# A change to a kernel

A Trainium2 kernel in Tile. Each change is traced through the code before it is run; then its result is given, and at the end why.

## The inputs

From the reference program:

~~~python
D_MODEL = 2048
BATCH = 1
SEQ = 256
DEPTH = 1
N_HEADS = 8
HEAD_DIM = 128
V_HEAD_DIM = 2 * HEAD_DIM
QK_WIDTH = N_HEADS * 2 * HEAD_DIM
ATTN_WIDTH = N_HEADS * V_HEAD_DIM
ROPE_THETA = 10000.0
Q_BLOCK = 128
SUBLN_EPS = 1e-5
LAMBDA_STD = 0.1
CONV_CH = D_MODEL
CONV_WIDTH = 31
LN_EPS = 1e-5
D_FF = 4 * D_MODEL
NORM_EPS = 1e-6
NEG_INF = -1e30
IN_WIDTH = 2 * QK_WIDTH + ATTN_WIDTH + 2 * CONV_CH + 2 * D_MODEL
SPLITS = (QK_WIDTH, 2 * QK_WIDTH, 2 * QK_WIDTH + ATTN_WIDTH,
          2 * QK_WIDTH + ATTN_WIDTH + 2 * CONV_CH,
          2 * QK_WIDTH + ATTN_WIDTH + 2 * CONV_CH + D_MODEL)
kernel_name = 'hybrid_diffattn_conformer_gated'
_first_inputs = setup_inputs
_narrow_inputs = setup_inputs
~~~

The reference program's inputs, by name, type and shape:

~~~text
x: float32 [1, 256, 2048]
pre_mix_gain: float32 [1, 2048]
w_in: float32 [1, 2048, 14336]
lambda_q1: float32 [1, 128]
lambda_k1: float32 [1, 128]
lambda_q2: float32 [1, 128]
lambda_k2: float32 [1, 128]
subln_gain: float32 [1, 256]
glu_bias: float32 [1, 4096]
dw_kernel: float32 [1, 31, 2048]
dw_bias: float32 [1, 2048]
conv_ln_gain: float32 [1, 2048]
conv_ln_bias: float32 [1, 2048]
w_conv_out: float32 [1, 2048, 2048]
b_conv_out: float32 [1, 2048]
w_out: float32 [1, 2048, 2048]
post_mix_gain: float32 [1, 2048]
pre_ff_gain: float32 [1, 2048]
w_ff1: float32 [1, 2048, 8192]
w_ff2: float32 [1, 8192, 2048]
post_ff_gain: float32 [1, 2048]
~~~

## The kernel

This version passes the check below.

~~~python
import math
from contextlib import ExitStack
import numpy as np
import concourse.bass as bass
import concourse.tile as tile
from concourse import mybir
from concourse.masks import make_identity
from concourse._compat import with_exitstack
F32 = mybir.dt.float32
F32R = mybir.dt.float32r
AF = mybir.ActivationFunctionType
ALU = mybir.AluOpType
AX = mybir.AxisListType
PSUM = bass.MemoryType.PSUM
P = 128
S = 256
NT = S // P
D = 2048
KT = D // P
NH = 8
HD = 128
VD = 256
CW = 31
DFF = 8192
CHUNK = 2048
NB = D // 512
SUBLN_EPS = 1e-5
LN_EPS = 1e-5
NORM_EPS = 1e-6
LAM_INIT = 0.8 - 0.6 * math.exp(0.0)
SCALE = HD ** -0.5
NEG_INF = -1e30
NQ = 4
WBUFS = 3
CONV_LATE = 4000
CHAIN = 400
CHAINS = 2
WARM = 27
AHEAD = 3
LAG = 4
V_PRE, V_GV, V_GG, V_DWB, V_LNG, V_LNB, V_FF, V_DW = 0, 1, 2, 3, 4, 5, 6, 7
NV = V_DW + CW
@with_exitstack
def tile_layer(ctx, tc, x, vecs, lams, rope_t, subln, b_conv, post_mix, post_ff,
               w_q, w_k, w_v, w_cv, w_cg, w_ga, w_gc, w_co, w_o, w_f1, w_f2, out):
    nc = tc.nc
    const = ctx.enter_context(tc.tile_pool(name="const", bufs=1))
    rawp = ctx.enter_context(tc.tile_pool(name="rawp", bufs=3))
    whp = ctx.enter_context(tc.tile_pool(name="whp", bufs=WBUFS))
    wlp = ctx.enter_context(tc.tile_pool(name="wlp", bufs=WBUFS))
    actp = ctx.enter_context(tc.tile_pool(name="actp", bufs=9))
    psm = ctx.enter_context(tc.tile_pool(name="psm", bufs=2, space=PSUM))
    psx = ctx.enter_context(tc.tile_pool(name="psx", bufs=1, space=PSUM))
    order = []
    for ct in range(KT):
        order += [w_cv[ct], w_cg[ct]]
    for g in range(NH // 2):
        for h in (2 * g, 2 * g + 1):
            order += [w_q[2 * h], w_q[2 * h + 1], w_k[2 * h], w_k[2 * h + 1]]
        order += [w_v[g, kc] for kc in range(4)]
    for w in (w_ga, w_gc, w_co, w_o):
        order += [w[n, kc] for n in range(NB) for kc in range(4)]
    order_len_before_ff = len(order)
    for q in range(NQ):
        order += [w_f1[q * KT + ct] for ct in range(KT)]
        order += [w_f2[n, q * 4 + kc] for n in range(NB) for kc in range(4)]
    n_mix = order_len_before_ff
    queue = []
    state = {"next": 0, "live": 0}
    def fill(pinned=False):
        while state["live"] < WBUFS and state["next"] < len(order):
            i = state["next"]
            raw = rawp.tile([P, CHUNK], F32, name="raw")
            wh = whp.tile([P, CHUNK], F32R, name="wh")
            wl = wlp.tile([P, CHUNK], F32R, name="wl")
            pieces = 4 if n_mix <= i < n_mix + 3 else 1
            w = CHUNK // pieces
            for j in range(pieces):
                sl = slice(j * w, (j + 1) * w)
                nc.sync.dma_start(raw[:, sl], order[i][:, sl])
                a = nc.scalar.copy(wh[:, sl], raw[:, sl])
                b = nc.vector.tensor_sub(wl[:, sl], raw[:, sl], wh[:, sl].bitcast(F32))
                if pinned:
                    tc.keep_in_program_order(a)
                    tc.keep_in_program_order(b)
            queue.append((wh, wl))
            state["next"] += 1
            state["live"] += 1
    def take():
        if not queue:
            fill()
        return queue.pop(0)
    def done(refill=True):
        state["live"] -= 1
        if refill:
            fill()
    class Act:
        def __init__(self, pool, name):
            self.tiles = [None] * (KT // 2)
            self.pool, self.name = pool, name
        def pair(self, j):
            if self.tiles[j] is None:
                self.tiles[j] = self.pool.tile([P, 2, 2 * S], F32R, name=self.name)
            return self.tiles[j]
        def hi(self, k, a=0, b=S):
            return self.pair(k // 2)[:, k % 2, a:b]
        def both(self, k):
            return self.pair(k // 2)[:, k % 2]
        def lo(self, k, a=0, b=S):
            return self.pair(k // 2)[:, k % 2, S + a:S + b]
        def put_pair(self, j, src):
            t = self.pair(j)
            nc.scalar.copy(t[:, :, 0:S], src)
            nc.vector.tensor_sub(t[:, :, S:], src, t[:, :, 0:S].bitcast(F32))
        def put(self, k, src):
            nc.scalar.copy(self.hi(k), src)
            nc.vector.tensor_sub(self.lo(k), src, self.hi(k).bitcast(F32))
        def put_gain(self, k, src, gain):
            a = nc.scalar.activation(self.hi(k), src, AF.Copy, scale=gain)
            b = nc.vector.scalar_tensor_tensor(self.lo(k), src, gain, self.hi(k).bitcast(F32),
                                               op0=ALU.mult, op1=ALU.subtract)
            return a, b
    def new_ps():
        return psm.tile([P, 2, 512], F32, name="ps")
    def ws_k(ps, wt, acts, k, pinned=False):
        wh, wl = wt
        sl = slice(k * P, (k + 1) * P)
        a = nc.tensor.matmul(ps, wh[:, sl], acts.both(k), start=(k == 0), stop=False)
        if pinned:
            tc.keep_in_program_order(a)
        b = nc.tensor.matmul(ps[:, S:], wl[:, sl], acts.hi(k), start=False, stop=(k == KT - 1))
        if pinned:
            tc.keep_in_program_order(b)
    def ws_pair(acts, together=False):
        ps = new_ps()
        if together:
            wts = [take(), take()]
            for k in range(KT // 2):
                for j in range(2):
                    ws_k(ps[:, j], wts[j], acts, k)
            for j in range(2):
                for k in range(KT // 2, KT):
                    ws_k(ps[:, j], wts[j], acts, k)
                done()
        else:
            for j in range(2):
                wt = take()
                for k in range(KT):
                    ws_k(ps[:, j], wt, acts, k)
                done()
        return ps
    def ws_sum(dst, ps):
        nc.scalar.copy(dst, ps[:, :, S:])
        nc.vector.tensor_tensor(dst, dst, ps[:, :, 0:S], op=ALU.add)
    def as_part(ps, wt, acts, kc, t):
        wh, wl = wt
        for kk in range(4):
            k = kc * 4 + kk
            sl = slice(kk * 512, (kk + 1) * 512)
            a, b = t * P, (t + 1) * P
            nc.tensor.matmul(ps, acts.hi(k, a, b), wh[:, sl], start=(k == 0), stop=False)
            nc.tensor.matmul(ps, acts.hi(k, a, b), wl[:, sl], start=False, stop=False)
            nc.tensor.matmul(ps, acts.lo(k, a, b), wh[:, sl], start=False, stop=(k == KT - 1))
    def as_block(acts, stagger=False, apart=False):
        ps = new_ps()
        pss = [ps[:, 0], aux_ps()] if apart else [ps[:, t] for t in range(NT)]
        for kc in range(2 if stagger else 4):
            wt = take()
            for t in range(NT):
                as_part(pss[t], wt, acts, kc, t)
            done(refill=not (apart and kc == 3))
        if stagger:
            wts = [take(), take()]
            for t in range(NT):
                for j in range(2):
                    as_part(pss[t], wts[j], acts, 2 + j, t)
            done()
            done()
        return pss
    def rsqrt(dst, src, eps_tile, scale=1.0):
        nc.scalar.activation(dst, src, AF.Sqrt, bias=eps_tile, scale=scale)
        nc.vector.reciprocal(dst, dst)
    XT = ["s0", "s1", "t", "o"]
    xi = [0]
    def aux_ps():
        tag = XT[xi[0] % 4]
        xi[0] += 1
        return psx.tile([P, 512], F32, name="aux", tag=tag)
    pin = tc.keep_in_program_order
    x_r = x.rearrange("(t p) d -> p t d", p=P)
    xst = ExitStack()
    xsp = xst.enter_context(tc.tile_pool(name="xsp", bufs=1))
    x_sb = xsp.tile([P, NT, D], F32, name="x_sb")
    for j in range(4):
        for t in range(NT):
            nc.sync.dma_start(x_sb[:, t, j * 512:(j + 1) * 512], x_r[:, t, j * 512:(j + 1) * 512])
    epsn = const.tile([P, 1], F32, name="epsn")
    nc.vector.memset(epsn, NORM_EPS)
    warm = const.tile([P, 1], F32, name="warm")
    nc.scalar.activation(warm, epsn, AF.Sqrt)
    ident = const.tile([P, P], F32, name="ident")
    make_identity(nc, ident)
    ones = const.tile([P, P], F32, name="ones")
    nc.vector.memset(ones, 1.0)
    epss = const.tile([P, 1], F32, name="epss")
    nc.vector.memset(epss, SUBLN_EPS)
    epsl = const.tile([P, 1], F32, name="epsl")
    nc.vector.memset(epsl, LN_EPS)
    mask = const.tile([P, S], F32, name="mask")
    nc.gpsimd.memset(mask, 0.0)
    nc.gpsimd.affine_select(mask[:, P:S], mask[:, P:S], pattern=[[-1, P]], compare_op=ALU.is_ge,
                            fill=NEG_INF, base=0, channel_multiplier=1)
    for i in range(WARM):
        pin(nc.tensor.matmul(aux_ps()[:, 0:P], ident, ident, start=True, stop=True))
    lead = [(rawp.tile([P, CHUNK], F32, name="raw"), whp.tile([P, CHUNK], F32R, name="wh"),
             wlp.tile([P, CHUNK], F32R, name="wl")) for i in range(3)]
    state["next"] = state["live"] = 3
    def lead_load(i, j):
        sl = slice(j * 512, (j + 1) * 512)
        pin(nc.sync.dma_start(lead[i][0][:, sl], order[i][:, sl]))
    def lead_hi(i, a, b):
        raw, wh, wl = lead[i]
        pin(nc.scalar.copy(wh[:, a:b], raw[:, a:b]))
    def lead_lo(i, a, b, eng):
        raw, wh, wl = lead[i]
        pin(eng.tensor_sub(wl[:, a:b], raw[:, a:b], wh[:, a:b].bitcast(F32)))
    lead_load(0, 0)
    vec = const.tile([P, KT, NV], F32, name="vec")
    pin(nc.sync.dma_start(vec, vecs))
    lead_load(1, 0)
    for j in range(1, 4):
        lead_load(0, j)
        lead_load(1, j)
    for j in range(4):
        lead_load(2, j)
    def vcol(ct, r):
        return vec[:, ct, r:r + 1]
    ss = const.tile([P, NT, 5], F32, name="ss")
    rr = const.tile([P, NT], F32, name="rr")
    xs = xsp.tile([P, NT, D], F32, name="xs")
    for j in range(4):
        for t in range(NT):
            a, b = j * 512, (j + 1) * 512
            if j == 3:
                b = a + 256
            if t == 0 or j == 3:
                sa = slice(b, b + 256) if j == 3 else slice(a, b)
                c = 4 if j == 3 else j
                pin(nc.scalar.activation(xs[:, t, sa], x_sb[:, t, sa], AF.Square, accum_out=ss[:, t, c:c + 1]))
            if t == 1 or j == 3:
                pin(nc.vector.tensor_tensor_reduce(xs[:, t, a:b], x_sb[:, t, a:b], x_sb[:, t, a:b], 1.0, 0.0,
                                                   op0=ALU.mult, op1=ALU.add, accum_out=ss[:, t, j:j + 1]))
    nc.vector.tensor_reduce(rr, ss, axis=AX.X, op=ALU.add)
    rsqrt(rr, rr, epsn, 1.0 / D)
    ua = Act(actp, "act")
    def scale_x(t, a, b):
        pin(nc.vector.tensor_scalar(xs[:, t, a:b], x_sb[:, t, a:b], rr[:, t:t + 1], None, op0=ALU.mult))
    turned = {}
    def turn(k):
        turned[k] = aux_ps()[:, 0:S]
        for t in range(NT):
            pin(nc.tensor.transpose(turned[k][:, t * P:(t + 1) * P], xs[:, t, k * P:(k + 1) * P], ident))
    lead_ps = new_ps()
    def lead_mm(i, k):
        ws_k(lead_ps[:, i], lead[i][1:], ua, k, pinned=True)
    for t in range(NT):
        scale_x(t, 0, P)
    lead_hi(0, 0, 512)
    lead_lo(0, 0, P, nc.vector)
    for t in range(NT):
        scale_x(t, P, 512)
    for k in range(AHEAD):
        turn(k)
    for k in range(KT):
        j, i = divmod(k, 4)
        for ins in ua.put_gain(k, turned[k], vcol(k, V_PRE)):
            pin(ins)
        if i == 0:
            lead_hi(1, j * 512, (j + 1) * 512)
            lead_lo(1, j * 512, (j + 1) * 512, nc.gpsimd)
        if k == 0:
            lead_lo(0, P, 512, nc.vector)
        if i < 2 and j < 3:
            scale_x(i, (j + 1) * 512, (j + 2) * 512)
        if i == 2 and j < 3:
            lead_hi(0, (j + 1) * 512, (j + 2) * 512)
        if i == 3 and j < 3:
            lead_lo(0, (j + 1) * 512, (j + 2) * 512, nc.vector)
        if j == 3:
            lead_hi(2, i * 512, (i + 1) * 512)
            lead_lo(2, i * 512, (i + 1) * 512, nc.gpsimd)
        lead_mm(0, k)
        if k + AHEAD < KT:
            turn(k + AHEAD)
        if k >= LAG:
            lead_mm(1, k - LAG)
    queue.append(lead[2][1:])
    done()
    for k in range(KT - LAG, KT):
        lead_mm(1, k)
    done()
    xst.close()
    rope_sb = const.tile([P, 2, S], F32, name="rope_sb")
    tc.keep_in_program_order(nc.sync.dma_start(rope_sb, rope_t))
    sub8 = const.tile([P, VD], F32, name="sub8")
    tc.keep_in_program_order(nc.sync.dma_start(sub8, subln.partition_broadcast(P)))
    lam_in = const.tile([P, 4, HD], F32, name="lam_in")
    tc.keep_in_program_order(nc.sync.dma_start(lam_in, lams.partition_broadcast(P)))
    mid = ExitStack()
    osb_p = mid.enter_context(tc.tile_pool(name="osb_p", bufs=1))
    o_sb = osb_p.tile([P, NT, D], F32, name="o_sb")
    oss = const.tile([P, NT, NH], F32, name="oss")
    cpool = mid.enter_context(tc.tile_pool(name="cpool", bufs=KT))
    lnp = mid.enter_context(tc.tile_pool(name="lnp", bufs=1))
    tmpp = mid.enter_context(tc.tile_pool(name="tmpp", bufs=2))
    y_all = lnp.tile([P, KT, S], F32, name="y_all")
    acc1 = lnp.tile([P, S], F32, name="acc1")
    acc2 = lnp.tile([P, S], F32, name="acc2")
    order_only = mybir.DependencyInfo(mybir.DependencyClass.NoSync, mybir.DependencyReason.DATA)
    tails = []
    def conv(ct, c):
        y = y_all[:, ct]
        with tc.high_priority(offset=-CONV_LATE):
            first = nc.vector.tensor_scalar(y, c[:, 0:S], vcol(ct, V_DW), vcol(ct, V_DWB), op0=ALU.mult, op1=ALU.add)
            if ct >= CHAINS:
                tc.add_manual_dep(first.ins, tails[ct - CHAINS].name, order_only, reason="few filters at a time")
            for j in range(1, CW):
                i = nc.vector.scalar_tensor_tensor(y, c[:, j:j + S], vcol(ct, V_DW + j), y, op0=ALU.mult, op1=ALU.add)
            tails.append(i.ins)
            if ct == 0:
                nc.vector.tensor_copy(acc1, y)
            else:
                nc.vector.tensor_tensor(acc1, acc1, y, op=ALU.add)
    for ct in range(KT):
        ps = ws_pair(ua) if ct else lead_ps
        z = tmpp.tile([P, 2, S], F32, name="z")
        ws_sum(z, ps)
        nc.scalar.activation(z[:, 1], z[:, 1], AF.Sigmoid, bias=vcol(ct, V_GG))
        c = cpool.tile([P, CW - 1 + S], F32, name="c")
        nc.gpsimd.memset(c[:, 0:CW - 1], 0.0)
        nc.vector.scalar_tensor_tensor(c[:, CW - 1:], z[:, 0], vcol(ct, V_GV), z[:, 1], op0=ALU.add, op1=ALU.mult)
        conv(ct, c)
    att = ExitStack()
    qkp = att.enter_context(tc.tile_pool(name="qkp", bufs=2))
    atp = att.enter_context(tc.tile_pool(name="atp", bufs=2))
    lam_s = const.tile([P, 4], F32, name="lam_s")
    lam_p = tmpp.tile([P, S], F32, name="sq").rearrange("p (a d) -> p a d", a=2)
    nc.vector.tensor_tensor(lam_p, lam_in[:, 0:4:2], lam_in[:, 1:4:2], op=ALU.mult)
    nc.vector.tensor_reduce(lam_s[:, 0:2], lam_p, axis=AX.X, op=ALU.add)
    tc.keep_in_program_order(nc.scalar.activation(lam_s[:, 0:2], lam_s[:, 0:2], AF.Exp))
    nc.vector.tensor_tensor(lam_s[:, 2:3], lam_s[:, 1:2], lam_s[:, 0:1], op=ALU.subtract)
    nlam = const.tile([P, 1], F32, name="nlam")
    nc.vector.tensor_scalar(nlam, lam_s[:, 2:3], -LAM_INIT, None, op0=ALU.add)
    nc.vector.tensor_scalar(sub8, sub8, 1.0 - LAM_INIT, None, op0=ALU.mult)
    def rope(dst):
        ps = ws_pair(ua)
        z = tmpp.tile([P, 2, S], F32, name="z")
        ws_sum(z, ps)
        sw = atp.tile([P, 2, S], F32, name="sw", bufs=1)
        nc.scalar.copy(sw[0:64], z[64:128])
        nc.scalar.copy(sw[64:128], z[0:64])
        nc.vector.tensor_tensor(z, z, rope_sb[:, 0:1].to_broadcast([P, 2, S]), op=ALU.mult)
        nc.vector.tensor_tensor(sw, sw, rope_sb[:, 1:2].to_broadcast([P, 2, S]), op=ALU.mult)
        nc.vector.tensor_tensor(dst, z, sw, op=ALU.add)
    def attend(h, qT, kT, v, vo):
        s0 = psx.tile([P, 512], F32, name="s0", tag="s0")
        s1 = psx.tile([P, 512], F32, name="s1", tag="s1")
        pr = atp.tile([P, 2, 3 * P], F32, name="pr")
        mx = atp.tile([P, 4], F32, name="mx")
        sm = atp.tile([P, 4], F32, name="sm")
        for m in range(2):
            a0 = s0[:, m * P:(m + 1) * P]
            a1 = s1[:, m * S:(m + 1) * S]
            nc.tensor.matmul(a0, qT[:, m, 0:P], kT[:, m, 0:P], start=True, stop=True)
            nc.tensor.matmul(a1, qT[:, m, P:S], kT[:, m, :], start=True, stop=True)
            nc.vector.tensor_tensor_reduce(pr[:, m, 0:P], a0, mask[:, P:S], 1.0, NEG_INF,
                                           op0=ALU.add, op1=ALU.max, accum_out=mx[:, 2 * m:2 * m + 1])
            nc.vector.tensor_tensor_reduce(pr[:, m, P:3 * P], a1, mask, 1.0, NEG_INF,
                                           op0=ALU.add, op1=ALU.max, accum_out=mx[:, 2 * m + 1:2 * m + 2])
        nc.vector.tensor_scalar(mx, mx, -SCALE, None, op0=ALU.mult)
        for m in range(2):
            for q, sl in ((0, slice(0, P)), (1, slice(P, 3 * P))):
                c = 2 * m + q
                nc.scalar.activation(pr[:, m, sl], pr[:, m, sl], AF.Exp, scale=SCALE, bias=mx[:, c:c + 1],
                                     accum_out=sm[:, c:c + 1])
        nc.vector.reciprocal(sm, sm)
        nc.vector.tensor_scalar(sm[:, 2:4], sm[:, 2:4], nlam, None, op0=ALU.mult)
        aa = atp.tile([P, 3 * P], F32, name="aa")
        for q, sl in ((0, slice(0, P)), (1, slice(P, 3 * P))):
            nc.scalar.activation(pr[:, 1, sl], pr[:, 1, sl], AF.Copy, scale=sm[:, 2 + q:3 + q])
            nc.vector.scalar_tensor_tensor(aa[:, sl], pr[:, 0, sl], sm[:, q:q + 1], pr[:, 1, sl],
                                           op0=ALU.mult, op1=ALU.add)
        pt = psx.tile([P, 512], F32, name="pt", tag="t")[:, 0:3 * P]
        for i in range(3):
            nc.tensor.transpose(pt[:, i * P:(i + 1) * P], aa[:, i * P:(i + 1) * P], ident)
        aT = atp.tile([P, 3 * P], F32, name="aT")
        nc.scalar.copy(aT, pt)
        po = psx.tile([P, 512], F32, name="po", tag="o").rearrange("p (t e) -> p t e", t=NT)
        nc.tensor.matmul(po[:, 0], aT[:, 0:P], v[:, 0, vo:vo + VD], start=True, stop=True)
        nc.tensor.matmul(po[:, 1], aT[:, P:2 * P], v[:, 0, vo:vo + VD], start=True, stop=False)
        nc.tensor.matmul(po[:, 1], aT[:, 2 * P:3 * P], v[:, 1, vo:vo + VD], start=False, stop=True)
        for t in range(NT):
            sq = tmpp.tile([P, VD], F32, name="sq")
            nc.scalar.activation(sq, po[:, t], AF.Square, scale=1.0 / math.sqrt(VD),
                                 accum_out=oss[:, t, h:h + 1])
        nc.vector.tensor_tensor(o_sb[:, :, h * VD:(h + 1) * VD], po,
                                sub8.unsqueeze(1).to_broadcast([P, NT, VD]), op=ALU.mult)
    for g in range(NH // 2):
        qk = []
        for h in (2 * g, 2 * g + 1):
            qT = qkp.tile([P, 2, S], F32, name="qT")
            kT = qkp.tile([P, 2, S], F32, name="kT")
            rope(qT)
            rope(kT)
            qk.append((qT, kT))
        ps = as_block(ua)
        v = qkp.tile([P, NT, 512], F32, name="v", bufs=1)
        for t in range(NT):
            nc.scalar.copy(v[:, t], ps[t])
        for i in range(2):
            attend(2 * g + i, qk[i][0], qk[i][1], v, i * VD)
    att.close()
    rsqrt(oss, oss, epss)
    gat = ExitStack()
    gp = gat.enter_context(tc.tile_pool(name="gp", bufs=3))
    gc = gat.enter_context(tc.tile_pool(name="gc", bufs=1))
    bco = gc.tile([P, D], F32, name="bco")
    nc.gpsimd.dma_start(bco, b_conv.partition_broadcast(P))
    for n in range(NB):
        ps = as_block(ua)
        for t in range(NT):
            sg = gp.tile([P, 512], F32, name="gt")
            nc.scalar.activation(sg, ps[t], AF.Sigmoid)
            for i in range(2):
                h = 2 * n + i
                dst = o_sb[:, t, h * VD:(h + 1) * VD]
                nc.vector.scalar_tensor_tensor(dst, dst, oss[:, t, h:h + 1], sg[:, i * VD:(i + 1) * VD],
                                               op0=ALU.mult, op1=ALU.mult)
    ca = Act(actp, "act")
    pm = aux_ps()[:, 0:S]
    nc.tensor.matmul(pm, ones, acc1, start=True, stop=True)
    nc.scalar.mul(acc1, pm, 1.0 / D)
    for j in range(4):
        yj = y_all[:, 4 * j:4 * j + 4]
        nc.vector.tensor_tensor(yj, yj, acc1.unsqueeze(1).to_broadcast([P, 4, S]), op=ALU.subtract)
        for ct in range(4 * j, 4 * j + 4):
            if ct == 0:
                nc.scalar.activation(acc2, y_all[:, ct], AF.Square)
            else:
                sq = tmpp.tile([P, S], F32, name="sq")
                nc.scalar.activation(sq, y_all[:, ct], AF.Square)
                nc.vector.tensor_tensor(acc2, acc2, sq, op=ALU.add)
    pv = aux_ps()[:, 0:S]
    nc.tensor.matmul(pv, ones, acc2, start=True, stop=True)
    rsqrt(acc2, pv, epsl, 1.0 / D)
    for j in range(8):
        yj = y_all[:, 2 * j:2 * j + 2]
        nc.vector.tensor_tensor(yj, yj, acc2.unsqueeze(1).to_broadcast([P, 2, S]), op=ALU.mult)
        sg = gp.tile([P, 512], F32, name="gt").rearrange("p (a t) -> p a t", a=2)
        for i in range(2):
            ct = 2 * j + i
            nc.scalar.activation(sg[:, i], y_all[:, ct], AF.Sigmoid, scale=vcol(ct, V_LNG), bias=vcol(ct, V_LNB))
            nc.vector.tensor_scalar(y_all[:, ct], y_all[:, ct], vcol(ct, V_LNG), vcol(ct, V_LNB),
                                    op0=ALU.mult, op1=ALU.add)
        nc.vector.tensor_tensor(yj, yj, sg, op=ALU.mult)
    sgc = gc.tile([P, NT, D], F32, name="sgc")
    for n in range(NB):
        ps = as_block(ua)
        for t in range(NT):
            nc.scalar.activation(sgc[:, t, n * 512:(n + 1) * 512], ps[t], AF.Sigmoid)
    for j in range(8):
        ca.put_pair(j, y_all[:, 2 * j:2 * j + 2])
    ma = Act(actp, "act")
    for n in range(NB):
        ps = as_block(ca)
        ns = slice(n * 512, (n + 1) * 512)
        for t in range(NT):
            tm = gp.tile([P, 512], F32, name="gt")
            nc.vector.tensor_tensor(tm, ps[t], bco[:, ns], op=ALU.add)
            nc.vector.tensor_tensor(tm, tm, sgc[:, t, ns], op=ALU.mult)
            nc.vector.tensor_tensor(o_sb[:, t, ns], o_sb[:, t, ns], tm, op=ALU.add)
        for j in (2 * n, 2 * n + 1):
            pt = aux_ps()
            for i in range(2):
                k = 2 * j + i
                for t in range(NT):
                    nc.tensor.transpose(pt[:, i * S + t * P:i * S + (t + 1) * P], o_sb[:, t, k * P:(k + 1) * P], ident)
            ma.put_pair(j, pt.rearrange("p (a t) -> p a t", a=2))
    gat.close()
    mid.close()
    fin = ctx.enter_context(tc.tile_pool(name="fin", bufs=1))
    fin2 = ctx.enter_context(tc.tile_pool(name="fin2", bufs=2))
    gpool = ctx.enter_context(tc.tile_pool(name="gpool", bufs=KT // 2))
    pmx = fin.tile([P, D], F32, name="pmx")
    nc.gpsimd.dma_start(pmx, post_mix.partition_broadcast(P))
    y_sb = fin.tile([P, NT, D], F32, name="y_sb")
    h_sb = fin.tile([P, NT, D], F32, name="h_sb")
    nc.gpsimd.dma_start(h_sb, x_r)
    yss = fin.tile([P, NT, NB], F32, name="yss")
    r1 = fin.tile([P, NT], F32, name="r1")
    ypre = fin.tile([P, NT], F32, name="ypre")
    hss = fin.tile([P, NT, NB], F32, name="hss")
    tc.keep_in_program_order(nc.scalar.activation(warm, epsn, AF.Sqrt))
    for n in range(NB):
        ps = as_block(ma, apart=(n == NB - 1))
        ns = slice(n * 512, (n + 1) * 512)
        with tc.high_priority(offset=CHAIN if n == NB - 1 else 0):
            for t in range(NT):
                sq = fin2.tile([P, 512], F32, name="fsq")
                nc.scalar.activation(sq, ps[t], AF.Square, accum_out=yss[:, t, n:n + 1])
                if n == NB - 1:
                    nc.scalar.activation(r1[:, t:t + 1], yss[:, t, n:n + 1], AF.Sqrt, bias=ypre[:, t:t + 1],
                                         scale=1.0 / D)
                if n < NB - 1 or t < NT - 1:
                    nc.vector.tensor_tensor(y_sb[:, t, ns], ps[t], pmx[:, ns], op=ALU.mult)
        if n == NB - 2:
            nc.vector.tensor_reduce(ypre, yss[:, :, 0:NB - 1], axis=AX.X, op=ALU.add)
            nc.vector.tensor_scalar(ypre, ypre, 1.0 / D, NORM_EPS, op0=ALU.mult, op1=ALU.add)
    def mix_out(n, t):
        ns = slice(n * 512, (n + 1) * 512)
        nc.vector.scalar_tensor_tensor(h_sb[:, t, ns], y_sb[:, t, ns], r1[:, t:t + 1], h_sb[:, t, ns],
                                       op0=ALU.mult, op1=ALU.add)
    u2 = Act(actp, "act")
    with tc.high_priority(offset=CHAIN):
        for t in range(NT):
            nc.vector.reciprocal(r1[:, t:t + 1], r1[:, t:t + 1])
            if t < NT - 1:
                for n in range(NB):
                    mix_out(n, t)
        for n in range(NB):
            if n == NB - 1:
                nc.vector.tensor_tensor(y_sb[:, NT - 1, ns], ps[NT - 1], pmx[:, ns], op=ALU.mult)
            mix_out(n, NT - 1)
            for k in range(4 * n, 4 * n + 4):
                pt = aux_ps()[:, 0:S]
                for t in range(NT):
                    nc.tensor.transpose(pt[:, t * P:(t + 1) * P], h_sb[:, t, k * P:(k + 1) * P], ident)
                u2.put_gain(k, pt, vcol(k, V_FF))
            if n == 1:
                fill(pinned=True)
    r2 = fin.tile([P, NT], F32, name="r2")
    r2b = fin.tile([P, S], F32, name="r2b")
    dg = fin.tile([P, NT, P], F32, name="dg")
    def second_norm():
        for t in range(NT):
            for n in range(NB):
                sq = fin2.tile([P, 512], F32, name="fsq")
                i = nc.scalar.activation(sq, h_sb[:, t, n * 512:(n + 1) * 512], AF.Square, accum_out=hss[:, t, n:n + 1])
                if t == 0 and n == 0:
                    tc.keep_in_program_order(i)
        nc.vector.tensor_reduce(r2, hss, axis=AX.X, op=ALU.add)
        rsqrt(r2, r2, epsn, 1.0 / D)
        pr2 = aux_ps()[:, 0:S]
        for t in range(NT):
            nc.vector.tensor_scalar(dg[:, t], ident, r2[:, t:t + 1], None, op0=ALU.mult)
            nc.tensor.matmul(pr2[:, t * P:(t + 1) * P], ones, dg[:, t], start=True, stop=True)
        nc.scalar.copy(r2b, pr2)
    pff = pmx
    nc.gpsimd.dma_start(pff, post_ff.partition_broadcast(P))
    acc = y_sb
    fss = fin.tile([P, NT, NB], F32, name="fss")
    fpre = fin.tile([P, NT], F32, name="fpre")
    r3 = fin.tile([P, NT], F32, name="r3")
    for q in range(NQ):
        ga = Act(gpool, "g")
        for j in range(KT // 2):
            ps = ws_pair(u2, together=(q == 0 and j == 0))
            if q == 0 and j == 0:
                second_norm()
            z = fin2.tile([P, 2, S], F32, name="z")
            ws_sum(z, ps)
            nc.vector.tensor_tensor(z, z, r2b.unsqueeze(1).to_broadcast([P, 2, S]), op=ALU.mult)
            gg = fin2.tile([P, 2, S], F32, name="gg")
            nc.vector.scalar_tensor_tensor(gg, z, 0.0, z, op0=ALU.max, op1=ALU.mult)
            ga.put_pair(j, gg)
        for n in range(NB):
            ps = as_block(ga, stagger=(q == NQ - 1 and n == NB - 1), apart=(q == NQ - 1 and n == NB - 1))
            ns = slice(n * 512, (n + 1) * 512)
            for t in range(NT):
                dst = acc[:, t, ns]
                if q == 0:
                    nc.scalar.copy(dst, ps[t])
                else:
                    nc.vector.tensor_tensor(dst, ps[t], dst, op=ALU.add)
                if q == NQ - 1:
                    last = n == NB - 1
                    with tc.high_priority(offset=CHAIN if last else 0):
                        sq = fin2.tile([P, 512], F32, name="fsq")
                        nc.scalar.activation(sq, dst, AF.Square, accum_out=fss[:, t, n:n + 1])
                        if last:
                            nc.scalar.activation(r3[:, t:t + 1], fss[:, t, n:n + 1], AF.Sqrt, bias=fpre[:, t:t + 1],
                                                 scale=1.0 / D)
                        nc.vector.tensor_tensor(dst, dst, pff[:, ns], op=ALU.mult)
                        if last:
                            nc.vector.reciprocal(r3[:, t:t + 1], r3[:, t:t + 1])
            if q == NQ - 1 and n == NB - 2:
                nc.vector.tensor_reduce(fpre, fss[:, :, 0:NB - 1], axis=AX.X, op=ALU.add)
                nc.vector.tensor_scalar(fpre, fpre, 1.0 / D, NORM_EPS, op0=ALU.mult, op1=ALU.add)
    out_r = out.rearrange("(t p) d -> p t d", p=P)
    for t in range(NT):
        for n in range(NB):
            ns = slice(n * 512, (n + 1) * 512)
            nc.vector.scalar_tensor_tensor(acc[:, t, ns], acc[:, t, ns], r3[:, t:t + 1], h_sb[:, t, ns],
                                           op0=ALU.mult, op1=ALU.add)
            nc.sync.dma_start(out_r[:, t, ns], acc[:, t, ns])
def _rope_tables():
    d = np.arange(0, HD, 2, dtype=np.float32)
    inv = (np.float32(1.0) / (np.float32(10000.0) ** (d / np.float32(HD)))).astype(np.float32)
    ang = (np.arange(S, dtype=np.float32)[None, :] * inv[:, None]).astype(np.float32)
    c, s = np.cos(ang), np.sin(ang)
    return np.stack([np.concatenate([c, c]), np.concatenate([-s, s])], axis=1).astype(np.float32)
def _by_column(w):
    n = w.shape[1] // P
    return np.ascontiguousarray(w.reshape(KT, P, n, P).transpose(2, 1, 0, 3).reshape(n, P, CHUNK))
def _by_block(w):
    kc, nb = w.shape[0] // 512, w.shape[1] // 512
    return np.ascontiguousarray(w.reshape(kc, 4, P, nb, 512).transpose(3, 0, 2, 1, 4).reshape(nb, kc, P, CHUNK))
def kernel(**inputs):
    import concourse.bacc as _bacc
    from concourse.bass_utils import run_bass_kernel_spmd as _run
    i = {k: np.asarray(v) for k, v in inputs.items()}
    vecs = np.concatenate([
        i["pre_mix_gain"], i["glu_bias"].reshape(2, D), i["dw_bias"], i["conv_ln_gain"], i["conv_ln_bias"],
        i["pre_ff_gain"], i["dw_kernel"][0]], axis=0)
    w_in = i["w_in"][0]
    seg = [w_in[:, j * D:(j + 1) * D] for j in range(7)]
    arrays = {
        "x": i["x"][0],
        "vecs": np.ascontiguousarray(vecs.reshape(NV, KT, P).transpose(2, 1, 0)),
        "lams": np.concatenate([i["lambda_q1"], i["lambda_k1"], i["lambda_q2"], i["lambda_k2"]], axis=0),
        "rope": _rope_tables(),
        "subln": i["subln_gain"][0],
        "b_conv": i["b_conv_out"][0],
        "post_mix": i["post_mix_gain"][0],
        "post_ff": i["post_ff_gain"][0],
        "w_q": _by_column(seg[0]),
        "w_k": _by_column(seg[1]),
        "w_v": _by_block(seg[2]),
        "w_cv": _by_column(seg[3]),
        "w_cg": _by_column(seg[4]),
        "w_ga": _by_block(seg[5]),
        "w_gc": _by_block(seg[6]),
        "w_co": _by_block(i["w_conv_out"][0]),
        "w_o": _by_block(i["w_out"][0]),
        "w_f1": _by_column(i["w_ff1"][0]),
        "w_f2": _by_block(i["w_ff2"][0]),
    }
    nc = _bacc.Bacc("TRN2", target_bir_lowering=False, num_devices=1)
    feed, args = {}, []
    for name, a in arrays.items():
        a = np.ascontiguousarray(a)
        feed[f"in_{name}_dram"] = a
        args.append(nc.dram_tensor(f"in_{name}_dram", a.shape, mybir.dt.from_np(a.dtype), kind="ExternalInput").ap())
    args.append(nc.dram_tensor("out_0_dram", (S, D), F32, kind="ExternalOutput").ap())
    with tile.TileContext(nc, schedule_with_timeline_sim=True) as tc:
        tile_layer(tc, *args)
    r = _run(nc, [feed], core_ids=[0])
    return np.asarray(r.results[0]["out_0_dram"]).reshape(1, S, D)
~~~

## The check

Each version is built for the chip and then run in the instruction-level simulator with its race detector on. The run must end, and the outputs must be finite and agree with the reference within bounds. A version can fail by a data race, a semaphore race, a deadlock, NaN or inf, wrong values, a read of memory that it has not written, or a refusal by the build. The simulator fills memory that was never written with NaN and refuses most reads of bytes that still belong to an earlier tile. Tile gives a tile its slot at its first write; tiles of one tag take their slots in the order in which the code first writes them, while other ready work may be reordered; a deadlock over slots is found when the kernel is built.

## Change 1, to the kernel above

~~~diff
--- before.py
+++ after.py
@@ -38,6 +38,7 @@
 WARM = 27
 AHEAD = 3
 LAG = 4
+EARLY = 3
 V_PRE, V_GV, V_GG, V_DWB, V_LNG, V_LNB, V_FF, V_DW = 0, 1, 2, 3, 4, 5, 6, 7
 NV = V_DW + CW
 @with_exitstack
@@ -67,25 +68,41 @@
     n_mix = order_len_before_ff
     queue = []
     state = {"next": 0, "live": 0}
-    def fill(pinned=False):
+    pin = tc.keep_in_program_order
+    def load(pieces):
+        i = state["next"]
+        state["next"] += 1
+        state["live"] += 1
+        chunk = (rawp.tile([P, CHUNK], F32, name="raw"), whp.tile([P, CHUNK], F32R, name="wh"),
+                 wlp.tile([P, CHUNK], F32R, name="wl"))
+        for j in range(pieces):
+            load_part(chunk, i, j, pieces)
+        queue.append(chunk[1:])
+        return chunk
+    def load_part(chunk, i, j, pieces, pinned=False):
+        w = CHUNK // pieces
+        sl = slice(j * w, (j + 1) * w)
+        a = nc.sync.dma_start(chunk[0][:, sl], order[i][:, sl])
+        if pinned:
+            pin(a)
+    def split_hi(chunk, a, b, pinned=False):
+        raw, wh, wl = chunk
+        i = nc.scalar.copy(wh[:, a:b], raw[:, a:b])
+        if pinned:
+            pin(i)
+    def split_lo(chunk, a, b, eng=None, pinned=False):
+        raw, wh, wl = chunk
+        i = (eng or nc.vector).tensor_sub(wl[:, a:b], raw[:, a:b], wh[:, a:b].bitcast(F32))
+        if pinned:
+            pin(i)
+    def fill():
         while state["live"] < WBUFS and state["next"] < len(order):
-            i = state["next"]
-            raw = rawp.tile([P, CHUNK], F32, name="raw")
-            wh = whp.tile([P, CHUNK], F32R, name="wh")
-            wl = wlp.tile([P, CHUNK], F32R, name="wl")
-            pieces = 4 if n_mix <= i < n_mix + 3 else 1
+            pieces = 4 if n_mix <= state["next"] < n_mix + 2 else 1
+            chunk = load(pieces)
             w = CHUNK // pieces
             for j in range(pieces):
-                sl = slice(j * w, (j + 1) * w)
-                nc.sync.dma_start(raw[:, sl], order[i][:, sl])
-                a = nc.scalar.copy(wh[:, sl], raw[:, sl])
-                b = nc.vector.tensor_sub(wl[:, sl], raw[:, sl], wh[:, sl].bitcast(F32))
-                if pinned:
-                    tc.keep_in_program_order(a)
-                    tc.keep_in_program_order(b)
-            queue.append((wh, wl))
-            state["next"] += 1
-            state["live"] += 1
+                split_hi(chunk, j * w, (j + 1) * w)
+                split_lo(chunk, j * w, (j + 1) * w)
     def take():
         if not queue:
             fill()
@@ -131,23 +148,13 @@
         b = nc.tensor.matmul(ps[:, S:], wl[:, sl], acts.hi(k), start=False, stop=(k == KT - 1))
         if pinned:
             tc.keep_in_program_order(b)
-    def ws_pair(acts, together=False):
+    def ws_pair(acts):
         ps = new_ps()
-        if together:
-            wts = [take(), take()]
-            for k in range(KT // 2):
-                for j in range(2):
-                    ws_k(ps[:, j], wts[j], acts, k)
-            for j in range(2):
-                for k in range(KT // 2, KT):
-                    ws_k(ps[:, j], wts[j], acts, k)
-                done()
-        else:
-            for j in range(2):
-                wt = take()
-                for k in range(KT):
-                    ws_k(ps[:, j], wt, acts, k)
-                done()
+        for j in range(2):
+            wt = take()
+            for k in range(KT):
+                ws_k(ps[:, j], wt, acts, k)
+            done()
         return ps
     def ws_sum(dst, ps):
         nc.scalar.copy(dst, ps[:, :, S:])
@@ -186,7 +193,29 @@
         tag = XT[xi[0] % 4]
         xi[0] += 1
         return psx.tile([P, 512], F32, name="aux", tag=tag)
-    pin = tc.keep_in_program_order
+    def stream(acts, src, gain, wts, hook, ident):
+        ps = new_ps()
+        turned = {}
+        def turn(k):
+            turned[k] = aux_ps()[:, 0:S]
+            for t in range(NT):
+                pin(nc.tensor.transpose(turned[k][:, t * P:(t + 1) * P], src[:, t, k * P:(k + 1) * P], ident))
+        for k in range(AHEAD):
+            turn(k)
+        for k in range(KT):
+            for i in acts.put_gain(k, turned.pop(k), vcol(k, gain)):
+                pin(i)
+            hook(*divmod(k, 4))
+            ws_k(ps[:, 0], wts[0], acts, k, pinned=True)
+            if k + AHEAD < KT:
+                turn(k + AHEAD)
+            if k >= LAG:
+                ws_k(ps[:, 1], wts[1], acts, k - LAG, pinned=True)
+        done()
+        for k in range(KT - LAG, KT):
+            ws_k(ps[:, 1], wts[1], acts, k, pinned=True)
+        done()
+        return ps
     x_r = x.rearrange("(t p) d -> p t d", p=P)
     xst = ExitStack()
     xsp = xst.enter_context(tc.tile_pool(name="xsp", bufs=1))
@@ -212,27 +241,16 @@
                             fill=NEG_INF, base=0, channel_multiplier=1)
     for i in range(WARM):
         pin(nc.tensor.matmul(aux_ps()[:, 0:P], ident, ident, start=True, stop=True))
-    lead = [(rawp.tile([P, CHUNK], F32, name="raw"), whp.tile([P, CHUNK], F32R, name="wh"),
-             wlp.tile([P, CHUNK], F32R, name="wl")) for i in range(3)]
-    state["next"] = state["live"] = 3
-    def lead_load(i, j):
-        sl = slice(j * 512, (j + 1) * 512)
-        pin(nc.sync.dma_start(lead[i][0][:, sl], order[i][:, sl]))
-    def lead_hi(i, a, b):
-        raw, wh, wl = lead[i]
-        pin(nc.scalar.copy(wh[:, a:b], raw[:, a:b]))
-    def lead_lo(i, a, b, eng):
-        raw, wh, wl = lead[i]
-        pin(eng.tensor_sub(wl[:, a:b], raw[:, a:b], wh[:, a:b].bitcast(F32)))
-    lead_load(0, 0)
+    lead = [load(0) for i in range(3)]
+    load_part(lead[0], 0, 0, 4, pinned=True)
     vec = const.tile([P, KT, NV], F32, name="vec")
     pin(nc.sync.dma_start(vec, vecs))
-    lead_load(1, 0)
+    load_part(lead[1], 1, 0, 4, pinned=True)
     for j in range(1, 4):
-        lead_load(0, j)
-        lead_load(1, j)
+        for i in range(2):
+            load_part(lead[i], i, j, 4, pinned=True)
     for j in range(4):
-        lead_load(2, j)
+        load_part(lead[2], 2, j, 4, pinned=True)
     def vcol(ct, r):
         return vec[:, ct, r:r + 1]
     ss = const.tile([P, NT, 5], F32, name="ss")
@@ -255,50 +273,31 @@
     ua = Act(actp, "act")
     def scale_x(t, a, b):
         pin(nc.vector.tensor_scalar(xs[:, t, a:b], x_sb[:, t, a:b], rr[:, t:t + 1], None, op0=ALU.mult))
-    turned = {}
-    def turn(k):
-        turned[k] = aux_ps()[:, 0:S]
-        for t in range(NT):
-            pin(nc.tensor.transpose(turned[k][:, t * P:(t + 1) * P], xs[:, t, k * P:(k + 1) * P], ident))
-    lead_ps = new_ps()
-    def lead_mm(i, k):
-        ws_k(lead_ps[:, i], lead[i][1:], ua, k, pinned=True)
+    def first_hook(j, i):
+        here = (j * 512, (j + 1) * 512)
+        ahead = ((j + 1) * 512, (j + 2) * 512)
+        if i == 0:
+            split_hi(lead[1], *here, pinned=True)
+            split_lo(lead[1], *here, eng=nc.gpsimd, pinned=True)
+        if j == 0 and i == 0:
+            split_lo(lead[0], P, 512, pinned=True)
+        if j < 3:
+            if i < 2:
+                scale_x(i, *ahead)
+            elif i == 2:
+                split_hi(lead[0], *ahead, pinned=True)
+            else:
+                split_lo(lead[0], *ahead, pinned=True)
+        else:
+            split_hi(lead[2], i * 512, (i + 1) * 512, pinned=True)
+            split_lo(lead[2], i * 512, (i + 1) * 512, eng=nc.gpsimd, pinned=True)
     for t in range(NT):
         scale_x(t, 0, P)
-    lead_hi(0, 0, 512)
-    lead_lo(0, 0, P, nc.vector)
+    split_hi(lead[0], 0, 512, pinned=True)
+    split_lo(lead[0], 0, P, pinned=True)
     for t in range(NT):
         scale_x(t, P, 512)
-    for k in range(AHEAD):
-        turn(k)
-    for k in range(KT):
-        j, i = divmod(k, 4)
-        for ins in ua.put_gain(k, turned[k], vcol(k, V_PRE)):
-            pin(ins)
-        if i == 0:
-            lead_hi(1, j * 512, (j + 1) * 512)
-            lead_lo(1, j * 512, (j + 1) * 512, nc.gpsimd)
-        if k == 0:
-            lead_lo(0, P, 512, nc.vector)
-        if i < 2 and j < 3:
-            scale_x(i, (j + 1) * 512, (j + 2) * 512)
-        if i == 2 and j < 3:
-            lead_hi(0, (j + 1) * 512, (j + 2) * 512)
-        if i == 3 and j < 3:
-            lead_lo(0, (j + 1) * 512, (j + 2) * 512, nc.vector)
-        if j == 3:
-            lead_hi(2, i * 512, (i + 1) * 512)
-            lead_lo(2, i * 512, (i + 1) * 512, nc.gpsimd)
-        lead_mm(0, k)
-        if k + AHEAD < KT:
-            turn(k + AHEAD)
-        if k >= LAG:
-            lead_mm(1, k - LAG)
-    queue.append(lead[2][1:])
-    done()
-    for k in range(KT - LAG, KT):
-        lead_mm(1, k)
-    done()
+    lead_ps = stream(ua, xs, V_PRE, [take(), take()], first_hook, ident)
     xst.close()
     rope_sb = const.tile([P, 2, S], F32, name="rope_sb")
     tc.keep_in_program_order(nc.sync.dma_start(rope_sb, rope_t))
@@ -516,45 +515,46 @@
         if n == NB - 2:
             nc.vector.tensor_reduce(ypre, yss[:, :, 0:NB - 1], axis=AX.X, op=ALU.add)
             nc.vector.tensor_scalar(ypre, ypre, 1.0 / D, NORM_EPS, op0=ALU.mult, op1=ALU.add)
-    def mix_out(n, t):
-        ns = slice(n * 512, (n + 1) * 512)
-        nc.vector.scalar_tensor_tensor(h_sb[:, t, ns], y_sb[:, t, ns], r1[:, t:t + 1], h_sb[:, t, ns],
-                                       op0=ALU.mult, op1=ALU.add)
+    def mix_out(t, a, b):
+        pin(nc.vector.scalar_tensor_tensor(h_sb[:, t, a:b], y_sb[:, t, a:b], r1[:, t:t + 1], h_sb[:, t, a:b],
+                                           op0=ALU.mult, op1=ALU.add))
+    def square(t, n):
+        sq = fin2.tile([P, 512], F32, name="fsq")
+        pin(nc.scalar.activation(sq, h_sb[:, t, n * 512:(n + 1) * 512], AF.Square, accum_out=hss[:, t, n:n + 1]))
+    def second_hook(j, i):
+        a, b = (j + 1) * 512, (j + 2) * 512
+        if i == 0 and j == 0:
+            pin(nc.vector.tensor_tensor(y_sb[:, NT - 1, ns], ps[NT - 1], pmx[:, ns], op=ALU.mult))
+        if i == 0 and EARLY <= j + 1 < NB:
+            mix_out(0, a, b)
+        if i == 1 and j < 3:
+            mix_out(1, a, b)
+        if i == 2:
+            split_hi(third, j * 512, (j + 1) * 512, pinned=True)
+            split_lo(third, j * 512, (j + 1) * 512, pinned=True)
+        if i == 3:
+            for t in range(NT):
+                square(t, j)
     u2 = Act(actp, "act")
     with tc.high_priority(offset=CHAIN):
-        for t in range(NT):
-            nc.vector.reciprocal(r1[:, t:t + 1], r1[:, t:t + 1])
-            if t < NT - 1:
-                for n in range(NB):
-                    mix_out(n, t)
-        for n in range(NB):
-            if n == NB - 1:
-                nc.vector.tensor_tensor(y_sb[:, NT - 1, ns], ps[NT - 1], pmx[:, ns], op=ALU.mult)
-            mix_out(n, NT - 1)
-            for k in range(4 * n, 4 * n + 4):
-                pt = aux_ps()[:, 0:S]
-                for t in range(NT):
-                    nc.tensor.transpose(pt[:, t * P:(t + 1) * P], h_sb[:, t, k * P:(k + 1) * P], ident)
-                u2.put_gain(k, pt, vcol(k, V_FF))
-            if n == 1:
-                fill(pinned=True)
+        third = load(4)
+        pin(nc.vector.reciprocal(r1[:, 0:1], r1[:, 0:1]))
+        for n in range(EARLY):
+            mix_out(0, n * 512, (n + 1) * 512)
+        pin(nc.vector.reciprocal(r1[:, 1:2], r1[:, 1:2]))
+        mix_out(1, 0, P)
+        mix_out(1, P, 512)
+        lead_ps = stream(u2, h_sb, V_FF, [take(), take()], second_hook, ident)
     r2 = fin.tile([P, NT], F32, name="r2")
     r2b = fin.tile([P, S], F32, name="r2b")
     dg = fin.tile([P, NT, P], F32, name="dg")
-    def second_norm():
-        for t in range(NT):
-            for n in range(NB):
-                sq = fin2.tile([P, 512], F32, name="fsq")
-                i = nc.scalar.activation(sq, h_sb[:, t, n * 512:(n + 1) * 512], AF.Square, accum_out=hss[:, t, n:n + 1])
-                if t == 0 and n == 0:
-                    tc.keep_in_program_order(i)
-        nc.vector.tensor_reduce(r2, hss, axis=AX.X, op=ALU.add)
-        rsqrt(r2, r2, epsn, 1.0 / D)
-        pr2 = aux_ps()[:, 0:S]
-        for t in range(NT):
-            nc.vector.tensor_scalar(dg[:, t], ident, r2[:, t:t + 1], None, op0=ALU.mult)
-            nc.tensor.matmul(pr2[:, t * P:(t + 1) * P], ones, dg[:, t], start=True, stop=True)
-        nc.scalar.copy(r2b, pr2)
+    nc.vector.tensor_reduce(r2, hss, axis=AX.X, op=ALU.add)
+    rsqrt(r2, r2, epsn, 1.0 / D)
+    pr2 = aux_ps()[:, 0:S]
+    for t in range(NT):
+        nc.vector.tensor_scalar(dg[:, t], ident, r2[:, t:t + 1], None, op0=ALU.mult)
+        nc.tensor.matmul(pr2[:, t * P:(t + 1) * P], ones, dg[:, t], start=True, stop=True)
+    nc.scalar.copy(r2b, pr2)
     pff = pmx
     nc.gpsimd.dma_start(pff, post_ff.partition_broadcast(P))
     acc = y_sb
@@ -564,9 +564,7 @@
     for q in range(NQ):
         ga = Act(gpool, "g")
         for j in range(KT // 2):
-            ps = ws_pair(u2, together=(q == 0 and j == 0))
-            if q == 0 and j == 0:
-                second_norm()
+            ps = ws_pair(u2) if q or j else lead_ps
             z = fin2.tile([P, 2, S], F32, name="z")
             ws_sum(z, ps)
             nc.vector.tensor_tensor(z, z, r2b.unsqueeze(1).to_broadcast([P, 2, S]), op=ALU.mult)
~~~

### Trace

1. Hunks in order.
 - `EARLY = 3`: a constant.
 - `fill` is split into `load`, `load_part`, `split_hi`, `split_lo`. Tags `raw`, `wh`, `wl` (3 slots each); the four-piece range becomes `n_mix..n_mix+1`.
 - `ws_pair` loses `together`.
 - `stream` is new: one `psm` tile (two banks), `aux` tags, transposes, `put_gain`, `hook`, pinned matmuls, two `done()` calls.
 - The lead tiles come from `load(0)`; `first_hook` holds the old inline body.
 - The second phase: `mix_out(t, a, b)` and `square` pinned, `second_hook`, `third = load(4)`, a second `stream`.
 - `second_norm` becomes inline code; the first feed-forward pair reads `lead_ps`.

2. Does `load(0)` break, since `w = CHUNK // pieces`? That division sits in `load_part`, and `for j in range(pieces)` makes no trips with 0. Three calls give indices 0, 1, 2, `next = live = 3`, and a queue of three pairs. The explicit `load_part(lead[i], i, j, 4, pinned=True)` calls cover columns 0:512 to 1536:2048 of each raw tile. All bytes are written.

3. First stream, trips by hand.
 - `[take(), take()]` pops chunks 0 and 1; chunk 2 stays at the head.
 - k=0: put_gain(0), `split_hi`/`split_lo` of lead[1] 0:512, `split_lo` of lead[0] 128:512, scale_x(0, 512:1024), matmul 0, turn(3).
 - k=1: scale_x(1, 512:1024) precedes turn(4), which reads columns 512:640.
 - k=9: scale_x(1, 1536:2048) precedes turn(12).
 - k=12..15: lead[2] is split in four parts.
 - lead[0] 512:1024 is split at k=2 and k=3, before matmul 4; lead[1] 0:512 is split at k=0, before its first matmul at k=4.

 At the end `done()` gives live 2 and loads chunk 3 behind chunk 2. Its `wh` slot is chunk 0's, whose last reader, `ws_k(ps[:, 0], ..., k=15)`, precedes it in the code.

4. Which chunks meet the second stream? Before the last take of `w_o`, live is 3: `n_mix-1`, `n_mix`, `n_mix+1`. `done(refill=not (apart and kc == 3))` leaves live 2 and next = `n_mix+2`. `third = load(4)` is therefore `n_mix+2`, live becomes 3, and the two takes return `n_mix` and `n_mix+1`, which `fill` already split. The `third` pair waits in the queue, and its splits come at k = 2, 6, 10, 14, columns 0:512 through 1536:2048. All four are emitted before any later pop. Its `wh` and `wl` slots are those of `n_mix-1`, whose last readers are `as_block` matmuls already emitted.

5. Does `second_hook` read the wrong `ps` or `ns`? `stream` has its own local `ps`; the closure refers to the one in `tile_layer`, still the list of the n=3 block when the hook runs. `ns` in that scope is 1536:2048, because the new loops assign only `n`. `lead_ps` is assigned after the call. The operands of the `y_sb` product are right.

6. Slot cycle on the `aux` tags: `ps[1]` of the n=3 block is an `aux` tile with tag X, followed round the four tags. turn(0), turn(1), turn(2) use the other three; turn(3) returns to X. Its remaining vector reader is the pinned `tensor_tensor(y_sb[:, NT - 1, ns], ps[NT - 1], ...)` in hook(0, 0), emitted at k=0 before turn(3) in the same trip. Ahead of it on the vector queue stand the reciprocals, five `mix_out` calls and put_gain(0), which needs only turn(0). Nothing there waits for turn(3). The other readers of X, a Square activation, belong to the block loop above. No cycle.

7. Are the `h_sb` columns mixed before they are transposed?
 - t=0: blocks 0, 1, 2 come before the stream; block 3 comes when `EARLY <= j + 1 < NB`, that is j=2 only, k=8.
 - t=1: 0:128 and 128:512 before the stream; blocks 1, 2, 3 at k=1, 5, 9.
 - turn(4) is issued at k=1 after the hook, turn(8) at k=5, turn(12) at k=9, each after its block.

 Each range is mixed exactly once. `y_sb[:, 1, 1536:2048]` is written at k=0, before the k=9 mix; `y_sb[:, 0, 1536:2048]` is written in the block loop, since `t < NT - 1`.

8. Squares: at i=3, `square(t, j)` for t=0, 1 reads block j at k=3, 7, 11, 15. Block 3 was mixed at k=8 and 9. All eight columns of `hss` are written before `tensor_reduce(r2, hss, ...)`. The `fsq` tiles are written only by the scalar engine and have no later reader, so two slots recycle.

9. PSUM accumulation: `ps[:, 0]` and `ps[:, 1]` are 512 fp32 each, one bank apiece. The Trainium skill's PSUM page says a first matmul clears the written-bits of its whole bank on the written quadrants; the two interleaved groups lie in different banks, and the 256-column `lo` update has no start flag. The `psm` tile takes the slot of the n=2 block, whose readers are already emitted. `lead_ps` keeps one slot until `ws_sum`; the next `ws_pair` takes the other.

10. `u2` tiles: `actp` has 9 slots and `ma` holds 8. u2's second pair needs an `ma` pair free, after the n=3 block's matmuls. `r1` depends on those same matmuls, so turn(0) already stands behind them. No backward wait.

11. Stream tail: `done()` loads `n_mix+3` into the slots of `n_mix`, all of whose matmuls are emitted; the second `done()` follows the last matmuls of `n_mix+1`. `third`'s `wh` is first written at k=2, before `n_mix+3`'s, so tag order holds.

12. Later reuse: `pff = pmx` is overwritten by a DMA emitted after the product in hook(0, 0), and `acc = y_sb` after every `mix_out`. Tile tracks both. `r2b` is written before the first `z` product reads it. No tile is added to any pool, so space is unchanged. Operands remain legal: `gpsimd` gets only SBUF tiles in `split_lo`, and the new vector product has one PSUM input.

13. Weighing: no step left a fault. The riskiest access is turn(3) reclaiming the bank of the n=3 `aux` tile; the product in `second_hook` at `i == 0 and j == 0`, emitted before it, closes that. Next is the late mix of `h_sb`, closed by k=8 and k=9 preceding turn(12). The forecast is that the version ends and agrees with the reference.

Verdict before the run: it passes the check (chance of passing: 90 in 100).

### Result

The version passed the check.

## Why change 1 passed

A near version deadlocked:

~~~text
DeadlockException: Deadlock detected!
Tile raw_6980 (needed by I-6983, InstDMACopy from kernel.py::85) is waiting for a slot of tag 'raw' (without tag= or offset=, a tile's tag is its name) of pool 'rawp' (bufs=3); all of that tag's slots are held by raw_6714, raw_6902, raw_6916.
Tile aux_6743 (needed by I-6744, InstMatmult from kernel.py::202) is waiting for a slot of tag 's1' of pool 'psx' (bufs=1); all of that tag's slots are held by aux_6574.
Tile wh_6903 (needed by I-6906, InstTensorCopy from kernel.py::90) is waiting for a slot of tag 'wh' (without tag= or offset=, a tile's tag is its name) of pool 'whp' (bufs=3); all of that tag's slots are held by wh_6630, wh_6669, wh_6715.
[cut]
~~~

From that version to this one:

~~~diff
--- before.py
+++ after.py
@@ -524,8 +524,8 @@
     def second_hook(j, i):
         a, b = (j + 1) * 512, (j + 2) * 512
-        if i == 0 and j == 1:
+        if i == 0 and j == 0:
             pin(nc.vector.tensor_tensor(y_sb[:, NT - 1, ns], ps[NT - 1], pmx[:, ns], op=ALU.mult))
-        if i == 0 and j == EARLY - 1:
-            mix_out(0, EARLY * 512, D)
+        if i == 0 and EARLY <= j + 1 < NB:
+            mix_out(0, a, b)
         if i == 1 and j < 3:
             mix_out(1, a, b)
~~~

The weak place is the bank that `ps[NT - 1]` holds in the last `w_o` block. Counting `aux_ps` calls (27 warm-up, 16 in the first `stream`, `pm`, `pv`, 8 for `ma`) makes that tile call 53 from zero, so its tag is `s1`. In the second `stream`, turn(0), turn(1), turn(2) take `t`, `o`, `s0`; turn(3), at k=0, takes `s1`, which has one slot. The slot is freed only after the pinned `tensor_tensor(y_sb[:, NT - 1, ns], ps[NT - 1], ...)`.

Here `if i == 0 and j == 0` puts that product at k=0, behind put_gain(0), which needs only turn(0). The near version's `j == 1` put it at k=4, behind the pinned put_gain(3), which reads turn(3). Turn(3) waited for the product, and the product stood behind turn(3)'s reader.

The message agrees: `aux_6743`, needed by an InstMatmult, waits for `s1`, held by `aux_6574`; counted through the diff, line 202 is the transpose in `turn`, so these are turn(3) and `ps[NT - 1]`. The `raw` and `wh` waits are likely downstream. The `mix_out` edit is inert: with `EARLY = 3` both forms mix 1536:2048 at k=8.

The rule, from the code and the message: a pinned release must not follow, on its engine, an instruction that needs the waiting tile.

On a chip. No chip run of this version is shown, and a pass in the simulator leaves that open.

The trace in hindsight. The forecast was right. Step 6 decided it: it put the product of `hook(0, 0)` ahead of turn(3) and listed what stands before it on the vector queue, the reciprocals, five `mix_out` calls and put_gain(0). It left the tag as X; the count gives `s1`, as in the message. The pass settles the slot doubts of steps 4, 6, 10 and 11, since the build found no cycle. No step rested on left-out lines.

To carry over. When a pinned instruction that last reads a one-slot PSUM tile is moved within a look-ahead loop, find the trip that reclaims that tag and check that the read precedes, on its own pinned engine, every instruction that needs the new tile.
